# A change to a kernel

A Trainium2 kernel in Tile for eight cores. Each change is traced through the code before it is run; then its result is given, and at the end why.

## The inputs

From the reference program:

~~~python
D_MODEL = 1024
BATCH = 1
SEQ = 512
DEPTH = 2
CHUNK = 64
N_MEM = 256
SB_HEADS = 8
SB_HEAD_DIM = 64
SB_WIDTH = SB_HEADS * SB_HEAD_DIM
SB_BLOCK = 128
CV_WIDTH = D_MODEL // 2
CV_KERNEL = 31
SC_WIDTH = D_MODEL // 2
SC_KERNEL = 3
N_BRANCH = 3
OFF_SB = 0
OFF_CV = OFF_SB + 3 * SB_WIDTH
OFF_SC = OFF_CV + 2 * CV_WIDTH
OFF_GATE = OFF_SC + 3 * SC_WIDTH
IN_WIDTH = OFF_GATE + N_BRANCH * D_MODEL
XA_HEADS = 4
XA_HEAD_DIM = D_MODEL // XA_HEADS
PEER_HEADS = 8
N_KEYS = 128
N_EXPERTS = N_KEYS * N_KEYS
PEER_KEY_DIM = 128
PEER_TOPK = 16
PEER_BLOCK = 128
kernel_name = "hybrid_sb_conformer_shortconv_peer_block"
_drawn_inputs = setup_float32
def setup_float32(seed: int = 0) -> dict:
    key = jax.random.key(0)
    ks = jax.random.split(key, 24)
    f32 = jnp.float32
    nrm = lambda k, shape, s: jax.random.normal(k, shape, f32) * s
    gain = lambda k, shape: 1.0 + 0.01 * jax.random.normal(k, shape, f32)
    L, D = DEPTH, D_MODEL
    return {
        "x": jax.random.normal(ks[0], (BATCH, SEQ, D), f32),
        "mem": jax.random.normal(ks[1], (BATCH, N_MEM, D), f32),
        "norm_mix_g": gain(ks[2], (L, D)),
        "w_in": nrm(ks[3], (L, D, IN_WIDTH), D ** -0.5),
        "conv_dw_w": nrm(ks[4], (L, CV_KERNEL, CV_WIDTH), CV_KERNEL ** -0.5),
        "conv_dw_b": nrm(ks[5], (L, CV_WIDTH), 0.01),
        "conv_ln_g": gain(ks[6], (L, CV_WIDTH)),
        "conv_ln_b": nrm(ks[7], (L, CV_WIDTH), 0.01),
        "sc_w": nrm(ks[8], (L, SC_KERNEL, SC_WIDTH), SC_KERNEL ** -0.5),
        "w_branch": nrm(ks[9], (L, N_BRANCH, SB_WIDTH, D), SB_WIDTH ** -0.5),
        "b_gate": nrm(ks[10], (L, N_BRANCH * D), 0.01),
        "w_out": nrm(ks[11], (L, D, D), D ** -0.5),
        "norm_xa_g": gain(ks[12], (L, D)),
        "norm_mem_g": gain(ks[13], (L, D)),
        "xa_wq": nrm(ks[14], (L, D, D), D ** -0.5),
        "xa_wkv": nrm(ks[15], (L, D, 2 * D), D ** -0.5),
        "xa_wo": nrm(ks[16], (L, D, D), D ** -0.5),
        "norm_ffn_g": gain(ks[17], (L, D)),
        "peer_wq": nrm(ks[18], (L, D, PEER_HEADS * 2 * PEER_KEY_DIM), D ** -0.5),
        "peer_keys": nrm(ks[19], (L, PEER_HEADS, 2, N_KEYS, PEER_KEY_DIM), PEER_KEY_DIM ** -0.5),
        "peer_u": nrm(ks[20], (L, N_EXPERTS, D), D ** -0.5),
        "peer_v": nrm(ks[21], (L, N_EXPERTS, D), PEER_HEADS ** -0.5),
        "final_g": gain(ks[22], (D,)),
    }
def setup_float32(seed=0):
    import zlib
    import numpy as np
    out = dict(_drawn_inputs(seed))
    spreads = {}
    factors = {'conv_ln_g': 3.082,
     'conv_ln_b': 3.306,
     'b_gate': 3.616,
     'norm_xa_g': 5.547,
     'norm_mem_g': 4.755,
     'final_g': 31.926,
     'norm_ffn_g': 3.615}
    for name, (base, spread) in spreads.items():
        noise = np.random.default_rng([zlib.crc32(name.encode()), seed]).standard_normal(out[name].shape)
        drawn = base * np.exp(spread * noise) if base else spread * noise
        out[name] = __import__('jax').numpy.asarray(drawn.astype(out[name].dtype))
    for name, factor in factors.items():
        out[name] = (out[name] * factor).astype(out[name].dtype)
    return out
def setup_inputs():
    return {k: jnp.asarray(v).astype(jnp.bfloat16) for k, v in setup_float32(0).items()}
~~~

## The kernel

This version passes the check below. Parts that the changes do not touch are left out, as marked.

~~~python
# ... lines 1 to 4 stand in the diff
    tile_mesh_allgather_device,
    tile_mesh_alltoall_device,
    tile_mesh_reducescatter_device,
)
F32 = mybir.dt.float32
BF = mybir.dt.bfloat16
I32 = mybir.dt.int32
FH = mybir.dt.float16
# ... lines 13 to 15 left out
RG = [list(range(8))]
# ... lines 17 to 29 left out
def kernel(tc, ins, outs):
    nc = tc.nc
    V, S, G, PE, SY = nc.vector, nc.scalar, nc.gpsimd, nc.tensor, nc.sync
    es = contextlib.ExitStack()
    with es:
        sb = es.enter_context(tc.tile_pool(name="sb", bufs=1))
# ... lines 36 to 50 stand in the diff
            [
                np.eye(128, dtype=np.float32),
                -(i128[:, None] >= i128[None, :]).astype(np.float32),
                -np.ones((128, 128), np.float32),
                lt,
                (1.0 - lt) * np.float32(-1e30),
                np.full((128, 128), 1.0 / 1024, np.float32),
                np.full((128, 128), 1.0 / 512, np.float32),
# ... lines 59 to 87 stand in the diff
        for nm, rows in (("norm_mix_g", 16), ("norm_xa_g", 16), ("norm_mem_g", 16), ("norm_ffn_g", 16),
                         ("conv_ln_g", 8), ("conv_ln_b", 8), ("b_gate", 6), ("final_g", 8)):
            src = ins[nm]
            if nm == "final_g":
# ... lines 92 to 116 stand in the diff
            w = T([128, 8, 1024], BF, tag)
# ... lines 118 to 128 stand in the diff
            W["wm", l] = load_wm(l)
            W["wg", l] = load_wg(l)
        def load_mix(l):
# ... lines 132 to 153 stand in the diff
        a0 = prow_at["conv_ln_g"]
        V.tensor_scalar(hcol[:, :], pcol[:, a0:a0 + 22], 0.5, None, ALU.mult)
        def gcol(nm, l):
            o = prow_at[nm] + 8 * l
            return pcol[:, o:o + 8]
        I2 = T([128, 64], F32, "I2")
        V.tensor_tensor(I2[:, :], ident[:, 0:64], ident[:, 64:128], ALU.add)
        def build_diag(l):
            w2 = T([128, 18], F32, "w2")
            V.memset(w2[:, :], 0.0)
            S.mul(w2[0:64, 0:16], ccol[0:64, l * 31:l * 31 + 16], 0.5)
            S.mul(w2[64:128, 0:15], ccol[64:128, l * 31 + 16:l * 31 + 31], 0.5)
            o = 62 + 3 * l
            S.copy(w2[0:64, 16:17], ccol[0:64, o:o + 1])
            S.copy(w2[64:128, 16:17], ccol[64:128, o + 1:o + 2])
            S.copy(w2[0:64, 17:18], ccol[0:64, o + 2:o + 3])
            dg = T([128, 18, 64], FH, "dg")
            V.tensor_tensor(dg[:, :, :], bc(I2[:, :].unsqueeze(1), (128, 18, 64)),
# ... lines 172 to 178 stand in the diff
        def rms(gc, out, lo=None):
            sq = T([128, 8, 64], BF, "b1", 3)
            S.activation(sq[:, :, :], hT[:, :, :], AF.Square)
            hg = T([128, 8, 64], F32, "f2", 3)
            V.tensor_tensor(hg[:, :, :], hT[:, :, :], bc(gc.unsqueeze(2), (128, 8, 64)), ALU.mult)
            ms = PS([128, 64])
# ... lines 185 to 254 stand in the diff
            qT = MZ[0:64, 2560:3072]
# ... lines 256 to 301 stand in the diff
            S.activation(th[:, :], p_c[64:128, :], AF.Tanh, scale=0.5)
            ub = YG[:, 3072:3614]
            V.memset(ub[0:64, 0:30], 0.0)
            V.memset(ub[64:128, 0:14], 0.0)
# ... lines 306 to 315 stand in the diff
            S.copy(xs[64:128, :], p_x[:, :])
            p_b = PS()
            proj(p_b[:, :], wm, 320, 448)
            S.copy(xs[0:64, :], p_b[0:64, :])
            sbuf_ = T([128, 514], FH, "scb")
            V.memset(sbuf_[0:64, 0:2], 0.0)
            V.memset(sbuf_[64:128, 0:1], 0.0)
# ... lines 323 to 351 stand in the diff
                PE.matmul(p_m[:, :], lhsT=onesC, rhs=uc[:, a, :], start=a == 0, stop=a == 3)
            mean = T([128, 64], F32, "mse", 2)
            S.copy(mean[:, :], p_m[:, :])
            xc = T([128, 4, 64], F32, "f2", 3)
            V.tensor_tensor(xc[:, :, :], uc, bc(mean[:, :].unsqueeze(1), (128, 4, 64)), ALU.subtract)
            xq = T([128, 4, 64], BF, "b1", 3)
            V.tensor_tensor(xq[:, :, :], xc[:, :, :], xc[:, :, :], ALU.mult)
            p_q = PS([128, 64])
# ... lines 360 to 367 stand in the diff
            tt = T([128, 4, 64], F32, "f2", 3)
# ... lines 369 to 377 stand in the diff
                        PE.matmul(p_p[:, d, :], lhsT=wsl, rhs=Yc[:, a, n, :], start=a == 0, stop=a == 3)
# ... lines 379 to 401 stand in the diff
            w = W["wq", l]
            p_q = PS([128, 8, 64])
            for d in range(8):
                for k in range(16):
                    PE.matmul(p_q[:, d, :], lhsT=w[:, k // 2, d * 128:(d + 1) * 128], rhs=(hn, hl)[k % 2][:, k // 2, :],
                              start=k == 0, stop=k == 15)
            q = T([128, 8, 64], FH, "b1", 3)
            S.mul(q[:, :, :], p_q[:, :, :], 1.0 / 16)
# ... lines 410 to 420 left out
            V.reduce_max(nmx[:, :], p_s[:, :, :], axis=AX.X)
            V.tensor_scalar(nmx[:, :], nmx[:, :], -1.0, None, ALU.mult)
            ssum = T([128, 2], F32, "ssum")
            ex = T([128, 2, 256], F32, "f2", 3)
            for hh in range(2):
                S.activation(ex[:, hh, :], p_s[:, hh, :], AF.Exp, bias=nmx[:, hh:hh + 1], accum_out=ssum[:, hh:hh + 1])
            V.reciprocal(ssum[:, :], ssum[:, :])
# ... lines 428 to 434 stand in the diff
            aT = T([128, 4, 128], FH, "b1", 3)
            V.tensor_copy(aT[:, :, :], p_t[:, :, :])
            p_o = PS([128, 8, 64])
            for hd in range(4):
                hp, hh = hd // 2, hd % 2
                for cb in range(2):
                    for mb in range(2):
                        PE.matmul(p_o[:, 2 * hd + cb, :],
# ... lines 443 to 445 left out
            S.copy(o[:, :, :], p_o[:, :, :])
            dense(W["wo", l], o, 1.0)
            dump(f"hxa{l}", hT[:, :, :])
        def load_u(l):
            W["u", l] = [load_rows(ins["peer_u"], l, g, f"UV{g}") for g in range(4)]
        def load_v(l):
            W["v", l] = [load_rows(ins["peer_v"], l, g, f"UV{g}") for g in range(4)]
# ... lines 453 to 473 stand in the diff
                if e % 2:
                    V.tensor_copy(dst, p_t[:, :, :])
                else:
                    S.copy(dst, p_t[:, :, :])
            W["UT", l] = UT
# ... lines 479 to 485 stand in the diff
            W["kT", l] = kT
        SEGS = ((0, 1, 16, 0), (1, 2, 8, 16), (3, 2, 4, 32), (5, 11, 2, 40))
        NC_ = 62
        def peer(l):
            hn = T([128, 8, 64], FH, "b1", 3)
            rms(gcol("norm_ffn_g", l), hn[:, :, :])
            HF = T([128, 8, 8, 64], FH, "HF")
# ... lines 493 to 498 left out
            for b in range(2):
                p_q = PS([128, 8, 64])
# ... lines 501 to 506 left out
            ks = []
            for hf in range(2):
# ... lines 509 to 561 left out
                V.tensor_tensor(g3[:, 0, :].rearrange("p (a n) -> p a n", a=2), ge[:, :, :],
                                bc(gs[:, :].unsqueeze(2), (128, 2, 16)), ALU.mult)
                gT = T([128, 3, 32], F32, "gT")
                V.transpose(out=gT[:, :, :].rearrange("p a n -> p (a n)"), in_=g3[:, :, :].rearrange("p a n -> p (a n)"))
                gb = T([128, 3, 32], FH, "gb", 2)
                V.tensor_copy(gb[:, :, :], gT[:, :, :])
                dump(f"gb{l}{hf}", gb[:, :, :])
                ks.append(gb)
# ... lines 570 to 616 stand in the diff
                            zv = Z[e // 8][:, e % 8, :].rearrange("p (s t) -> p s t", t=64)[:, :, 32 * hf:32 * hf + 32]
                            PE.matmul(p_y[:, j, :], lhsT=Vt[e // 4][:, e % 4, d * 128:(d + 1) * 128], rhs=zv,
                                      start=e == 0, stop=e == 15)
                    dst = YS[:, hf, :].rearrange("p (s d t) -> p s d t", s=8, t=32)[:, :, 2 * db:2 * db + 2, :]
                    src = p_y[:, :, :].rearrange("p d (s t) -> p s d t", t=32)
                    if db % 2:
                        V.tensor_copy(dst, src)
                    else:
                        S.copy(dst, src)
                tile_mesh_reducescatter_device(tc, yr[:, hf, :], YS[:, hf, :].rearrange("p (s f) -> p s f", s=8),
                                               "R p S f -> S p f", replica_groups=RG)
# ... lines 628 to 650 stand in the diff
        V.tensor_copy(fs[:, :], p_f[:, :, :].rearrange("p a b -> p (a b)"))
        FA = T([128, 8, 512], BF, "HF")
        tile_mesh_allgather_device(tc, FA[:, :, :], fs[:, :], "R p f -> S p R f", replica_groups=RG)
        for hh in range(2):
            SY.dma_start(out=outs[0][0, :, hh * 512:(hh + 1) * 512].rearrange("(s t) d -> t s d", t=64),
                         in_=FA[64 * hh:64 * hh + 64, :, :])
~~~

## The check

Each version is built for the chip and then run in the instruction-level simulator with its race detector on. The run must end, and the outputs must be finite and agree with the reference within bounds. A version can fail by a data race, a semaphore race, a deadlock, NaN or inf, wrong values, a read of memory that it has not written, or a refusal by the build. The simulator fills memory that was never written with NaN and refuses most reads of bytes that still belong to an earlier tile. Tile gives a tile its slot at its first write; tiles of one tag take their slots in the order in which the code first writes them, while other ready work may be reordered; a deadlock over slots is found when the kernel is built.

## Change 1, to the kernel above

~~~diff
--- before.py
+++ after.py
@@ -1,4 +1,5 @@
 import contextlib
+import ml_dtypes
 import numpy as np
 from concourse import bass, mybir
 from concourse.kernels.custom_comms.mesh import (
@@ -36,15 +37,28 @@
         pp = es.enter_context(tc.tile_pool(name="pp", bufs=1, space=bass.MemoryType.PSUM))
         def T(shape, dt, tag, bufs=None):
             return sb.tile(shape, dt, name=tag, tag=tag, bufs=bufs)
-        def PS(shape=(128, 512), dt=F32, tag="ps", bufs=6):
-            return pp.tile(list(shape), dt, name=tag, tag=tag, bufs=bufs)
+        NB = {"ps": 2, "z": 4, "tp": 2}
+        def PS(shape=(128, 512), dt=F32, tag="ps", bufs=None):
+            return pp.tile(list(shape), dt, name=tag, tag=tag, bufs=NB[tag])
+        DEP = mybir.DependencyInfo(mybir.DependencyClass.Sync, mybir.DependencyReason.DATA)
+        flight = []
+        gates = []
+        def ld(out, in_, depth=3):
+            i = SY.dma_start(out=out, in_=in_).ins
+            if len(flight) >= depth:
+                tc.add_manual_dep(i, flight[-depth].name, DEP, reason="pace")
+            for g in gates:
+                tc.add_manual_dep(i, g.name, DEP, reason="gate")
+            gates.clear()
+            flight.append(i)
+        def gate(i):
+            gates.append(i.ins)
         def dump(name, ap):
             if DUMP is not None:
                 d = nc.dram_tensor("dbg_" + name, list(ap.shape), ap.dtype, kind="ExternalOutput")
                 nc.sync.dma_start(out=d[tuple(slice(None) for _ in ap.shape)], in_=ap)
         def bc(ap, shape):
             return ap.to_broadcast(list(shape))
-        pid = SY.partition_id()
         i128 = np.arange(128)
         lt = (i128[:, None] < i128[None, :]).astype(np.float32)
         cst = np.concatenate(
@@ -59,29 +73,41 @@
             ],
             axis=1,
         ).astype(np.float32)
-        cst_d = nc.inline_tensor(cst, name="cst")
+        cst_d = nc.inline_tensor(cst.astype(ml_dtypes.bfloat16), name="cst")
+        xin = T([64, 1024], BF, "f2", 3)
+        SY.dma_start(out=xin[:, :], in_=ins["x"][0, :, :])
         cons = T([128, 7, 128], BF, "cons")
-        G.dma_start(out=cons[:, :, :], in_=cst_d[:, :].rearrange("p (a b) -> p a b", b=128))
+        S.dma_start(out=cons[:, :, :], in_=cst_d[:, :].rearrange("p (a b) -> p a b", b=128))
         ident, ntri, nones, mask01, mbias, onesD, onesC = (cons[:, i, :] for i in range(7))
         identf = T([128, 128], F32, "Yc")
         V.tensor_copy(identf[:, :], ident)
         identh = T([128, 128], FH, "identh")
         V.tensor_copy(identh[:, :], ident)
-        sel_np = np.zeros((8, 128, 2), np.float32)
-        sel_np[:4, :, 0] = 1.0
-        sel_np[4:, :, 1] = 1.0
-        sel_d = nc.inline_tensor(sel_np, name="sel")
-        sel = T([128, 2], F32, "sel")
-        SY.dma_start(out=sel[:, :], in_=sel_d[bass.ds(pid, 1), :, :].rearrange("o p c -> (o p) c"))
         iota_i = T([128, 128], I32, "iota_i")
         G.iota(iota_i[:, :], [[1, 128]], base=0, channel_multiplier=0)
         iotaE = T([128, 128, 16], BF, "iotaE")
         G.iota(iotaE[:, :, :], [[1, 128], [0, 16]], base=0, channel_multiplier=0,
                allow_small_or_imprecise_dtypes=True)
-        mhalf = T([128, 64], F32, "mhalf")
-        V.memset(mhalf[:, :], -0.5)
-        xin = T([64, 1024], BF, "f2", 3)
-        SY.dma_start(out=xin[:, :], in_=ins["x"][0, :, :])
+        MAGIC = float(0x5F1FFFF9)
+        RC = 0.703952253
+        def rsq(out, src, scale, eps):
+            shp = list(out.shape)
+            m = T(shp, F32, "rsm")
+            y = T(shp, F32, "rsy")
+            t = T(shp, F32, "rst")
+            m, y, t = (v[tuple(slice(None) for _ in shp)] for v in (m, y, t))
+            if scale is None:
+                V.tensor_scalar(m, src, eps, None, ALU.add)
+            else:
+                V.tensor_scalar(m, src, scale, eps, ALU.mult, ALU.add)
+            V.tensor_scalar(t.bitcast(I32), m.bitcast(I32), 1, None, ALU.logical_shift_right)
+            V.tensor_scalar(y.bitcast(I32), t.bitcast(I32), -1.0, MAGIC, ALU.mult, ALU.add)
+            V.tensor_tensor(t, y, y, ALU.mult)
+            V.scalar_tensor_tensor(t, t, -1.0, m, ALU.mult, ALU.mult)
+            V.scalar_tensor_tensor(y, t, 2.38924456, y, ALU.add, ALU.mult)
+            V.tensor_tensor(t, y, y, ALU.mult)
+            V.scalar_tensor_tensor(t, t, -0.5 * RC ** 3, m, ALU.mult, ALU.mult)
+            V.scalar_tensor_tensor(out, t, 1.5 * RC, y, ALU.add, ALU.mult)
         prow = T([94, 128], BF, "cand")
         r = 0
         prow_at = {}
@@ -92,25 +118,32 @@
                 v = src[:].rearrange("(k p) -> k p", p=128)
             else:
                 v = src[:, :].rearrange("l (k p) -> (l k) p", p=128)
-            SY.dma_start(out=prow[r:r + rows, :], in_=v)
+            (SY if nm == "norm_mix_g" else S).dma_start(out=prow[r:r + rows, :], in_=v)
             prow_at[nm] = r
             r += rows
         crow = T([70, 128], BF, "cand2")
         for hf in range(2):
             cs = slice(hf * 64, hf * 64 + 64)
-            SY.dma_start(out=crow[0:62, cs], in_=ins["conv_dw_w"][:, :, :].rearrange("l k c -> (l k) c"))
-            SY.dma_start(out=crow[62:68, cs], in_=ins["sc_w"][:, :, :].rearrange("l k c -> (l k) c"))
-            SY.dma_start(out=crow[68:70, cs], in_=ins["conv_dw_b"][:, :])
+            S.dma_start(out=crow[0:62, cs], in_=ins["conv_dw_w"][:, :, :].rearrange("l k c -> (l k) c"))
+            S.dma_start(out=crow[62:68, cs], in_=ins["sc_w"][:, :, :].rearrange("l k c -> (l k) c"))
+            S.dma_start(out=crow[68:70, cs], in_=ins["conv_dw_b"][:, :])
+        pid = SY.partition_id()
+        sel_np = np.zeros((8, 128, 2), np.float32)
+        sel_np[:4, :, 0] = 1.0
+        sel_np[4:, :, 1] = 1.0
+        sel_d = nc.inline_tensor(sel_np, name="sel")
+        sel = T([128, 2], F32, "sel")
+        SY.dma_start(out=sel[:, :], in_=sel_d[bass.ds(pid, 1), :, :].rearrange("o p c -> (o p) c"))
         def load_wm(l):
             wm = T([128, 8, 512], BF, "wm")
             wsrc = ins["w_in"][l, :, 0:4096].rearrange("(k p) (g c) -> k p g c", p=128, c=512)
             for k in range(8):
-                SY.dma_start(out=wm[:, k, :].rearrange("p (g c) -> p g c", c=64),
-                             in_=wsrc[k][:, :, bass.ds(pid * 64, 64)])
+                ld(out=wm[:, k, :].rearrange("p (g c) -> p g c", c=64),
+                             in_=wsrc[k][:, :, bass.ds(pid * 64, 64)], depth=8)
             return wm
         def load_wg(l):
             wg = T([128, 8, 384], BF, "wg")
-            SY.dma_start(out=wg[:, :, :],
+            ld(out=wg[:, :, :],
                          in_=ins["w_in"][l, :, 4096:7168].rearrange("(k p) c -> p k c", p=128)[:, :, bass.ds(pid * 384, 384)])
             return wg
         def load_sq(src, tag, parts=2):
@@ -118,11 +151,11 @@
             v = src.rearrange("(k p) c -> p k c", p=128)
             st = 8 // parts
             for i in range(parts):
-                SY.dma_start(out=w[:, i * st:(i + 1) * st, :], in_=v[:, i * st:(i + 1) * st, :])
+                ld(out=w[:, i * st:(i + 1) * st, :], in_=v[:, i * st:(i + 1) * st, :])
             return w
         def load_rows(dram, l, g, tag):
             t = T([128, 4, 1024], BF, tag)
-            SY.dma_start(out=t[:, :, :], in_=dram[l, g * 512:(g + 1) * 512, :].rearrange("(a p) d -> p a d", p=128))
+            ld(out=t[:, :, :], in_=dram[l, g * 512:(g + 1) * 512, :].rearrange("(a p) d -> p a d", p=128))
             return t
         W = {}
         def load_first(l):
@@ -132,22 +165,21 @@
             wb = ins["w_branch"]
             w01 = T([128, 8, 1024], BF, "R0")
             for n in range(2):
-                SY.dma_start(out=w01[:, n * 4:n * 4 + 4, :], in_=wb[l, n, :, :].rearrange("(a p) d -> p a d", p=128))
+                ld(out=w01[:, n * 4:n * 4 + 4, :], in_=wb[l, n, :, :].rearrange("(a p) d -> p a d", p=128))
             w2 = T([128, 4, 1024], BF, "R1")
-            SY.dma_start(out=w2[:, :, :], in_=wb[l, 2, :, :].rearrange("(a p) d -> p a d", p=128))
+            ld(out=w2[:, :, :], in_=wb[l, 2, :, :].rearrange("(a p) d -> p a d", p=128))
             W["wbr", l] = (w01, w2)
             W["wout", l] = load_sq(ins["w_out"][l, :, :], "R2")
         def load_xa(l):
             W["wq", l] = load_sq(ins["xa_wq"][l, :, :], "R3")
             W["wo", l] = load_sq(ins["xa_wo"][l, :, :], "R4")
         load_first(0)
-        load_mix(0)
         pcol = T([128, 94], F32, "pcol")
-        pt = PS([128, 94], BF, "tp", 2)
+        pt = PS([128, 94], BF, "tp")
         PE.transpose(pt[:, :], prow[:, :], ident[0:94, 0:94])
         V.tensor_copy(pcol[:, :], pt[:, :])
         ccol = T([128, 70], F32, "ccol")
-        pt = PS([128, 70], BF, "tp", 2)
+        pt = PS([128, 70], BF, "tp")
         PE.transpose(pt[:, :], crow[:, :], ident[0:70, 0:70])
         V.tensor_copy(ccol[:, :], pt[:, :])
         hcol = T([128, 22], F32, "hcol")
@@ -172,7 +204,7 @@
                             bc(w2[:, :].unsqueeze(2), (128, 18, 64)), ALU.mult)
             return dg
         hT = T([128, 8, 64], F32, "hT")
-        px = PS([128, 8, 64], BF, "tp", 2)
+        px = PS([128, 8, 64], BF, "tp")
         for k in range(8):
             PE.transpose(px[:, k, :], xin[:, k * 128:(k + 1) * 128], ident[0:64, 0:64])
         V.tensor_copy(hT[:, :, :], px[:, :, :])
@@ -185,70 +217,73 @@
             for k in range(8):
                 PE.matmul(ms[:, :], lhsT=onesD, rhs=sq[:, k, :], start=k == 0, stop=k == 7)
             mse = T([128, 64], F32, "mse", 2)
-            V.tensor_scalar(mse[:, :], ms[:, :], 1e-6, None, ALU.add)
-            G.tensor_tensor(mse[:, :], mse[:, :], mhalf[:, :], ALU.pow)
+            rsq(mse[:, :], ms[:, :], None, 1e-6)
             if lo is None:
                 V.tensor_tensor(out, hg[:, :, :], bc(mse[:, :].unsqueeze(1), (128, 8, 64)), ALU.mult)
             else:
                 V.tensor_tensor(hg[:, :, :], hg[:, :, :], bc(mse[:, :].unsqueeze(1), (128, 8, 64)), ALU.mult)
                 S.copy(out, hg[:, :, :])
                 V.tensor_tensor(lo, hg[:, :, :], out, ALU.subtract)
-        mraw = T([128, 2, 1024], BF, "UT1")
-        mnat = T([128, 2, 1024], F32, "UT0")
-        SY.dma_start(out=mraw[:, :, :], in_=ins["mem"][0, :, :].rearrange("(a p) d -> p a d", p=128))
-        wkv = T([128, 2, 8, 256], BF, "UT3")
-        for l in range(2):
-            SY.dma_start(out=wkv[:, l, :, :], in_=ins["xa_wkv"][l, :, :].rearrange("(k p) c -> p k c", p=128))
-        mnT = T([128, 2, 8, 256], FH, "UT2")
-        mnL = T([128, 2, 8, 256], FH, "HF")
-        mss = T([128, 2], F32, "mss")
-        mjunk = T([128, 1024], BF, "f2", 3)
-        for a in range(2):
-            S.activation(mjunk[:, :], mraw[:, a, :], AF.Square, accum_out=mss[:, a:a + 1])
-        V.tensor_scalar(mss[:, :], mss[:, :], 1.0 / 1024, 1e-6, ALU.mult, ALU.add)
-        G.tensor_tensor(mss[:, :], mss[:, :], mhalf[:, 0:2], ALU.pow)
-        for a in range(2):
-            V.tensor_scalar(mnat[:, a, :], mraw[:, a, :], mss[:, a:a + 1], None, ALU.mult)
-        for k2 in range(4):
-            pm = PS([128, 2, 256], F32, "tp", 2)
-            for j in range(2):
-                for a in range(2):
-                    PE.transpose(pm[:, j, a * 128:(a + 1) * 128],
-                                 mnat[:, a, (2 * k2 + j) * 128:(2 * k2 + j + 1) * 128], identf[:, :])
+        KVs = T([128, 2, 2, 512], FH, "KVs")
+        MEM = {}
+        def mem_load():
+            mraw = T([128, 2, 1024], BF, "UT1")
+            mnat = T([128, 2, 1024], F32, "UT0")
+            ld(out=mraw[:, :, :], in_=ins["mem"][0, :, :].rearrange("(a p) d -> p a d", p=128))
+            wkv = T([128, 2, 8, 256], BF, "UT3")
             for l in range(2):
-                mg32 = T([128, 2, 256], F32, "f2", 3)
-                V.tensor_tensor(mg32[:, :, :], pm[:, :, :],
-                                bc(gcol("norm_mem_g", l)[:, 2 * k2:2 * k2 + 2].unsqueeze(2), (128, 2, 256)), ALU.mult)
-                S.copy(mnT[:, l, 2 * k2:2 * k2 + 2, :], mg32[:, :, :])
-                V.tensor_tensor(mnL[:, l, 2 * k2:2 * k2 + 2, :], mg32[:, :, :], mnT[:, l, 2 * k2:2 * k2 + 2, :], ALU.subtract)
-        KVs = T([128, 2, 2, 512], FH, "KVs")
-        for l in range(2):
-            pk = PS([128, 2, 256])
-            for cb in range(2):
-                for k in range(16):
-                    m = (mnT, mnL)[k // 8]
-                    PE.matmul(pk[:, cb, :], lhsT=wkv[:, l, k % 8, cb * 128:(cb + 1) * 128], rhs=m[:, l, k % 8, :],
-                              start=k == 0, stop=k == 15)
-            pv = PS([128, 2, 256])
-            for mb in range(2):
-                for k in range(16):
-                    m = (mnT, mnL)[k // 8]
-                    PE.matmul(pv[:, mb, :], lhsT=m[:, l, k % 8, mb * 128:(mb + 1) * 128], rhs=wkv[:, l, k % 8, :],
-                              start=k == 0, stop=k == 15)
-            tk = T([128, 512], F32, "f2", 3)
-            V.tensor_scalar(tk[:, :], pk[:, :, :].rearrange("p a b -> p (a b)"), sel[:, 0:1], None, ALU.mult)
-            V.scalar_tensor_tensor(tk[:, :], pv[:, :, :].rearrange("p a b -> p (a b)"), sel[:, 1:2], tk[:, :],
-                                   ALU.mult, ALU.add)
-            S.copy(KVs[:, l, 0, :], tk[:, :])
-            V.tensor_tensor(KVs[:, l, 1, :], tk[:, :], KVs[:, l, 0, :], ALU.subtract)
-        def mixer(l):
+                ld(out=wkv[:, l, :, :], in_=ins["xa_wkv"][l, :, :].rearrange("(k p) c -> p k c", p=128))
+            MEM["t"] = (mraw, mnat, wkv)
+        def mem_kv():
+            mraw, mnat, wkv = MEM["t"]
+            mnT = T([128, 2, 8, 256], FH, "UT2")
+            mnL = T([128, 2, 8, 256], FH, "HF")
+            mss = T([128, 2], F32, "mss")
+            mjunk = T([128, 1024], BF, "f2", 3)
+            for a in range(2):
+                S.activation(mjunk[:, :], mraw[:, a, :], AF.Square, accum_out=mss[:, a:a + 1])
+            rsq(mss[:, :], mss[:, :], 1.0 / 1024, 1e-6)
+            for a in range(2):
+                V.tensor_scalar(mnat[:, a, :], mraw[:, a, :], mss[:, a:a + 1], None, ALU.mult)
+            for k2 in range(4):
+                pm = PS([128, 2, 256], F32, "tp")
+                for j in range(2):
+                    for a in range(2):
+                        PE.transpose(pm[:, j, a * 128:(a + 1) * 128],
+                                     mnat[:, a, (2 * k2 + j) * 128:(2 * k2 + j + 1) * 128], identf[:, :])
+                for l in range(2):
+                    mg32 = T([128, 2, 256], F32, "f2", 3)
+                    V.tensor_tensor(mg32[:, :, :], pm[:, :, :],
+                                    bc(gcol("norm_mem_g", l)[:, 2 * k2:2 * k2 + 2].unsqueeze(2), (128, 2, 256)), ALU.mult)
+                    S.copy(mnT[:, l, 2 * k2:2 * k2 + 2, :], mg32[:, :, :])
+                    V.tensor_tensor(mnL[:, l, 2 * k2:2 * k2 + 2, :], mg32[:, :, :], mnT[:, l, 2 * k2:2 * k2 + 2, :], ALU.subtract)
+            for l in range(2):
+                pk = PS([128, 2, 256], F32, "tp")
+                for cb in range(2):
+                    for k in range(16):
+                        m = (mnT, mnL)[k // 8]
+                        PE.matmul(pk[:, cb, :], lhsT=wkv[:, l, k % 8, cb * 128:(cb + 1) * 128], rhs=m[:, l, k % 8, :],
+                                  start=k == 0, stop=k == 15)
+                pv = PS([128, 2, 256], F32, "tp")
+                for mb in range(2):
+                    for k in range(16):
+                        m = (mnT, mnL)[k // 8]
+                        PE.matmul(pv[:, mb, :], lhsT=m[:, l, k % 8, mb * 128:(mb + 1) * 128], rhs=wkv[:, l, k % 8, :],
+                                  start=k == 0, stop=k == 15)
+                tk = T([128, 512], F32, "f2", 3)
+                V.tensor_scalar(tk[:, :], pk[:, :, :].rearrange("p a b -> p (a b)"), sel[:, 0:1], None, ALU.mult)
+                V.scalar_tensor_tensor(tk[:, :], pv[:, :, :].rearrange("p a b -> p (a b)"), sel[:, 1:2], tk[:, :],
+                                       ALU.mult, ALU.add)
+                S.copy(KVs[:, l, 0, :], tk[:, :])
+                V.tensor_tensor(KVs[:, l, 1, :], tk[:, :], KVs[:, l, 0, :], ALU.subtract)
+        def mixer(l, filler=None):
             wm, wg = W["wm", l], W["wg", l]
-            dg = build_diag(l)
             xn = T([128, 8, 64], FH, "b1", 3)
             rms(gcol("norm_mix_g", l), xn[:, :, :])
             X = T([128, 8, 8, 64], FH, "ZA")
             tile_mesh_allgather_device(tc, X[:, :, :, :].rearrange("p s k t -> p s (k t)"),
                                        xn[:, :, :].rearrange("p k t -> p (k t)"), "R p f -> S p R f", replica_groups=RG)
+            dg = build_diag(l)
             MZ = T([128, 4096], FH, "ZB")
             sp = MZ[:, 0:1280]
             at = MZ[:, 1280:2560]
@@ -256,46 +291,40 @@
             kT = MZ[0:64, 3072:3584]
             vS = MZ[:, 3584:3840]
             YG = T([128, 4096], FH, "HF")
-            Y = YG[0:64, 0:1536].rearrange("p (s n t) -> p s n t", s=8, n=3)
+            Y12 = YG[0:64, 0:1024].rearrange("p (s n t) -> p s n t", s=8, n=2)
+            Y0 = YG[0:64, 1024:1536].rearrange("p (s t) -> p s t", s=8)
+            Y12r = YG[64:128, 0:1024]
+            Y0r = YG[64:128, 1024:1536]
             GT = YG[:, 1536:3072].rearrange("p (s n t) -> p s n t", s=8, n=3)
             def proj(ps, w, lo, hi):
+                r = None
                 for k in range(8):
-                    PE.matmul(ps, lhsT=w[:, k, lo:hi], rhs=X[:, :, k, :], start=k == 0, stop=k == 7)
+                    i = PE.matmul(ps, lhsT=w[:, k, lo:hi], rhs=X[:, :, k, :], start=k == 0, stop=k == 7)
+                    r = r or i
+                return r
             p_qk = PS()
-            proj(p_qk[:, :], wm, 0, 128)
+            first = proj(p_qk[:, :], wm, 0, 128)
             S.mul(qT, p_qk[0:64, :], 0.125)
             V.tensor_copy(kT, p_qk[64:128, :])
+            gate(first)
+            if l == 0:
+                mem_load()
+                load_mix(0)
+                load_u(0)
+                load_xa(0)
+            else:
+                load_u(1)
             zs = []
             for i in range(4):
-                z = PS()
+                z = PS(tag="z")
                 PE.matmul(z[:, 128 * i:512], lhsT=kT[:, 128 * i:128 * i + 128], rhs=qT[:, 128 * i:512],
                           start=True, stop=False, skip_group_check=True)
                 zs.append(z)
             offs = [0, 512, 896, 1152]
-            for i in range(4):
+            for i in (3, 2, 1, 0):
                 n = 512 - 128 * i
                 S.activation(sp[:, offs[i]:offs[i] + n], zs[i][:, 128 * i:512], AF.Softplus)
                 V.tensor_tensor(sp[:, offs[i]:offs[i] + 128], sp[:, offs[i]:offs[i] + 128], mask01, ALU.mult)
-            p_v = PS([128, 4, 64])
-            for st in range(8):
-                for k in range(8):
-                    PE.matmul(p_v[64 * (st % 2):64 * (st % 2) + 64, st // 2, :], lhsT=X[:, st, k, :], rhs=wm[:, k, 128:192],
-                              start=k == 0, stop=k == 7)
-            V.tensor_copy(vS, p_v[:, :, :].rearrange("p a b -> p (a b)"))
-            for i in range(4):
-                PE.matmul(zs[i][:, 128 * i:128 * i + 128], lhsT=ident, rhs=mbias, start=False, stop=False,
-                          skip_group_check=True)
-                PE.matmul(zs[i][:, 128 * i:512], lhsT=ntri, rhs=sp[:, offs[i]:offs[i] + 512 - 128 * i],
-                          start=False, stop=i == 3, skip_group_check=True)
-                for j in range(i + 1, 4):
-                    PE.matmul(zs[i][:, 128 * j:512], lhsT=nones, rhs=sp[:, offs[j]:offs[j] + 512 - 128 * j],
-                              start=False, stop=j == 3, skip_group_check=True)
-                S.activation(at[:, offs[i]:offs[i] + 512 - 128 * i], zs[i][:, 128 * i:512], AF.Exp)
-            p_o = PS([64, 512])
-            for i in range(4):
-                PE.matmul(p_o[:, 128 * i:512], lhsT=vS[:, 64 * i:64 * i + 64], rhs=at[:, offs[i]:offs[i] + 512 - 128 * i],
-                          start=i == 0, stop=i == 3, skip_group_check=True)
-            V.tensor_copy(Y[:, :, 0, :], p_o[:, :].rearrange("p (s t) -> p s t", t=64))
             p_c = PS()
             proj(p_c[:, :], wm, 192, 320)
             th = T([64, 512], F32, "f2", 3)
@@ -306,10 +335,6 @@
             V.memset(ub[64:128, 526:528], 0.0)
             V.scalar_tensor_tensor(ub[0:64, 30:542], th[:, :], 1.0, p_c[0:64, :], ALU.add, ALU.mult)
             V.tensor_copy(ub[64:128, 14:526], ub[0:64, 30:542])
-            p_u = PS([64, 512])
-            for kk in range(16):
-                PE.matmul(p_u[:, :], lhsT=dg[:, kk, :], rhs=ub[:, kk:kk + 512], start=kk == 0, stop=kk == 15)
-            V.tensor_scalar(Y[:, :, 1, :], p_u[:, :].rearrange("p (s t) -> p s t", t=64), ccol[0:64, 68 + l:69 + l], None, ALU.add)
             p_x = PS([64, 512])
             proj(p_x[:, :], wm, 448, 512)
             xs = T([128, 512], FH, "b1", 3)
@@ -323,29 +348,56 @@
             V.memset(sbuf_[64:128, 513:514], 0.0)
             V.tensor_tensor(sbuf_[64:128, 1:513], xs[64:128, :], p_b[64:128, :], ALU.mult)
             V.tensor_copy(sbuf_[0:64, 2:514], sbuf_[64:128, 1:513])
+            p_u = PS([64, 512])
+            for kk in range(16):
+                PE.matmul(p_u[:, :], lhsT=dg[:, kk, :], rhs=ub[:, kk:kk + 512], start=kk == 0, stop=kk == 15)
+            V.tensor_scalar(Y12[:, :, 0, :], p_u[:, :].rearrange("p (s t) -> p s t", t=64), ccol[0:64, 68 + l:69 + l], None, ALU.add)
             p_s = PS([64, 512])
             PE.matmul(p_s[:, :], lhsT=dg[:, 16, :], rhs=sbuf_[:, 0:512], start=True, stop=False)
             PE.matmul(p_s[:, :], lhsT=dg[:, 17, :], rhs=sbuf_[:, 2:514], start=False, stop=True)
-            V.tensor_tensor(Y[:, :, 2, :], xs[0:64, :].rearrange("p (s t) -> p s t", t=64),
+            V.tensor_tensor(Y12[:, :, 1, :], xs[0:64, :].rearrange("p (s t) -> p s t", t=64),
                             p_s[:, :].rearrange("p (s t) -> p s t", t=64), ALU.mult)
+            tile_mesh_alltoall_device(tc, Y12r.rearrange("p (s f) -> p s f", s=8),
+                                      YG[0:64, 0:1024].rearrange("p (s f) -> p s f", s=8), replica_groups=RG)
+            p_v = PS([128, 4, 64])
+            for st in range(8):
+                for k in range(8):
+                    PE.matmul(p_v[64 * (st % 2):64 * (st % 2) + 64, st // 2, :], lhsT=X[:, st, k, :], rhs=wm[:, k, 128:192],
+                              start=k == 0, stop=k == 7)
+            V.tensor_copy(vS, p_v[:, :, :].rearrange("p a b -> p (a b)"))
+            for i in (3, 2, 1, 0):
+                PE.matmul(zs[i][:, 128 * i:128 * i + 128], lhsT=ident, rhs=mbias, start=False, stop=False,
+                          skip_group_check=True)
+                PE.matmul(zs[i][:, 128 * i:512], lhsT=ntri, rhs=sp[:, offs[i]:offs[i] + 512 - 128 * i],
+                          start=False, stop=i == 3, skip_group_check=True)
+                for j in range(i + 1, 4):
+                    PE.matmul(zs[i][:, 128 * j:512], lhsT=nones, rhs=sp[:, offs[j]:offs[j] + 512 - 128 * j],
+                              start=False, stop=j == 3, skip_group_check=True)
+                S.activation(at[:, offs[i]:offs[i] + 512 - 128 * i], zs[i][:, 128 * i:512], AF.Exp)
             for j in range(3):
                 p_g = PS()
                 proj(p_g[:, :], wg, j * 128, j * 128 + 128)
                 S.activation(GT[:, :, j, :], p_g[:, :].rearrange("p (s t) -> p s t", t=64), AF.Tanh,
                              bias=hcol[:, 16 + 3 * l + j:17 + 3 * l + j], scale=0.5)
-            YGr = T([128, 3072], FH, "wg")
-            Yr = YGr[0:64, 0:1536]
-            GTr = YGr[:, 1536:3072]
+            p_o = PS([64, 512])
+            for i in range(4):
+                PE.matmul(p_o[:, 128 * i:512], lhsT=vS[:, 64 * i:64 * i + 64], rhs=at[:, offs[i]:offs[i] + 512 - 128 * i],
+                          start=i == 0, stop=i == 3, skip_group_check=True)
+            V.tensor_copy(Y0, p_o[:, :].rearrange("p (s t) -> p s t", t=64))
+            GTf = T([128, 1536], FH, "wg")
+            GTr = GTf[:, :]
+            tile_mesh_alltoall_device(tc, Y0r.rearrange("p (s f) -> p s f", s=8),
+                                      YG[0:64, 1024:1536].rearrange("p (s f) -> p s f", s=8), replica_groups=RG)
             tile_mesh_alltoall_device(tc, GTr.rearrange("p (s f) -> p s f", s=8),
                                       YG[:, 1536:3072].rearrange("p (s f) -> p s f", s=8), replica_groups=RG)
-            tile_mesh_alltoall_device(tc, Yr.rearrange("p (s f) -> p s f", s=8),
-                                      YG[0:64, 0:1536].rearrange("p (s f) -> p s f", s=8), replica_groups=RG)
-            dump(f"Y{l}", YG[0:64, 0:1536])
-            dump(f"G{l}", YG[:, 1536:3072])
-            Yv = Yr.rearrange("p (a two n t) -> p a two n t", two=2, n=3, t=64)
+            if filler is not None:
+                filler()
+            KVt = load_kv(l)
+            Yv = Y12r.rearrange("p (a two n t) -> p a two n t", two=2, n=2, t=64)
+            Yw = Y0r.rearrange("p (a two t) -> p a two t", two=2, t=64)
             Yc = T([128, 4, 3, 64], FH, "Yc")
-            V.tensor_copy(Yc[0:64, :, :, :], Yv[:, :, 0, :, :])
-            V.tensor_copy(Yc[64:128, :, :, :], Yv[:, :, 1, :, :])
+            for h2 in range(2):
+                V.tensor_copy(Yc[64 * h2:64 * h2 + 64, :, 1:3, :], Yv[:, :, h2, :, :])
             uc = Yc[:, :, 1, :]
             p_m = PS([128, 64])
             for a in range(4):
@@ -360,8 +412,7 @@
             for a in range(4):
                 PE.matmul(p_q[:, :], lhsT=onesC, rhs=xq[:, a, :], start=a == 0, stop=a == 3)
             rs = T([128, 64], F32, "mse", 2)
-            V.tensor_scalar(rs[:, :], p_q[:, :], 1e-5, None, ALU.add)
-            G.tensor_tensor(rs[:, :], rs[:, :], mhalf[:, :], ALU.pow)
+            rsq(rs[:, :], p_q[:, :], None, 1e-5)
             V.tensor_tensor(xc[:, :, :], xc[:, :, :], bc(hcol[:, 4 * l:4 * l + 4].unsqueeze(2), (128, 4, 64)), ALU.mult)
             V.tensor_tensor(xc[:, :, :], xc[:, :, :], bc(rs[:, :].unsqueeze(1), (128, 4, 64)), ALU.mult)
             V.tensor_tensor(xc[:, :, :], xc[:, :, :], bc(hcol[:, 8 + 4 * l:12 + 4 * l].unsqueeze(2), (128, 4, 64)), ALU.add)
@@ -369,9 +420,8 @@
             S.activation(tt[:, :, :], xc[:, :, :], AF.Tanh)
             V.scalar_tensor_tensor(uc, tt[:, :, :], 1.0, xc[:, :, :], ALU.add, ALU.mult)
             w01, w2 = W["wbr", l]
-            m = []
-            for n in (0, 2, 1):
-                p_p = PS([128, 8, 64])
+            def branch(n):
+                p_p = PS([128, 8, 64], tag="z")
                 for d in range(8):
                     for a in range(4):
                         wsl = w01[:, n * 4 + a, d * 128:(d + 1) * 128] if n < 2 else w2[:, a, d * 128:(d + 1) * 128]
@@ -379,23 +429,32 @@
                 mm = T([128, 512], F32, "f2", 3)
                 V.scalar_tensor_tensor(mm[:, :], GTr[:, n * 512:(n + 1) * 512], 1.0,
                                        p_p[:, :, :].rearrange("p a b -> p (a b)"), ALU.add, ALU.mult)
-                m.append(mm)
-            V.tensor_tensor(m[0][:, :], m[0][:, :], m[1][:, :], ALU.add)
+                return mm
+            m2 = branch(2)
+            m1 = branch(1)
+            V.tensor_tensor(m1[:, :], m1[:, :], m2[:, :], ALU.add)
+            for h2 in range(2):
+                V.tensor_copy(Yc[64 * h2:64 * h2 + 64, :, 0, :], Yw[:, :, h2, :])
+            m0 = branch(0)
             mg = T([128, 8, 64], FH, "b1", 3)
-            V.tensor_tensor(mg[:, :, :].rearrange("p a b -> p (a b)"), m[0][:, :], m[2][:, :], ALU.add)
+            V.tensor_tensor(mg[:, :, :].rearrange("p a b -> p (a b)"), m0[:, :], m1[:, :], ALU.add)
             dense(W["wout", l], mg, 0.5)
             dump(f"hmix{l}", hT[:, :, :])
+            return KVt
         def dense(w, act, scale):
             p_h = PS([128, 8, 64])
             for d in range(8):
                 for k in range(8):
                     PE.matmul(p_h[:, d, :], lhsT=w[:, k, d * 128:(d + 1) * 128], rhs=act[:, k, :], start=k == 0, stop=k == 7)
             V.scalar_tensor_tensor(hT[:, :, :], p_h[:, :, :], scale, hT[:, :, :], ALU.mult, ALU.add)
-        def xattn(l):
+        def load_kv(l):
             KV = T([128, 8, 512], FH, "ZB")
             tile_mesh_allgather_device(tc, KV[:, :, :], KVs[:, l, 0, :], "R p f -> S p R f", replica_groups=RG)
             KL = T([128, 8, 512], FH, "ZA")
             tile_mesh_allgather_device(tc, KL[:, :, :], KVs[:, l, 1, :], "R p f -> S p R f", replica_groups=RG)
+            return KV, KL
+        def xattn(l, KVt):
+            KV, KL = KVt
             hn = T([128, 8, 64], FH, "b1", 3)
             hl = T([128, 8, 64], FH, "b1", 3)
             rms(gcol("norm_xa_g", l), hn[:, :, :], hl[:, :, :])
@@ -428,7 +487,7 @@
             a = T([128, 2, 256], FH, "b1", 3)
             for hh in range(2):
                 V.tensor_scalar(a[:, hh, :], ex[:, hh, :], ssum[:, hh:hh + 1], None, ALU.mult)
-            p_t = PS([128, 4, 128], FH, "tp", 2)
+            p_t = PS([128, 4, 128], FH)
             for hh in range(2):
                 for mb in range(2):
                     PE.transpose(p_t[:, 2 * hh + mb, :], a[:, hh, mb * 128:(mb + 1) * 128], identh[:, :])
@@ -453,21 +512,21 @@
         def load_peer(l):
             kk2 = T([128, 2, 16, 128], BF, "R1")
             kraw = kk2[:, 0, :, :]
-            SY.dma_start(out=kraw[:, :, :], in_=ins["peer_keys"][l, :, :, :, :].rearrange("h q n c -> n (h q) c"))
+            ld(out=kraw[:, :, :], in_=ins["peer_keys"][l, :, :, :, :].rearrange("h q n c -> n (h q) c"))
             W["kraw", l] = kk2
             wp = ins["peer_wq"][l, :, :].rearrange("(k p) c -> p k c", p=128)
             res = []
             for i, tag in enumerate(("R0", "R2")):
                 t = T([128, 8, 1024], BF, tag)
                 for j in range(2):
-                    SY.dma_start(out=t[:, 4 * j:4 * j + 4, :], in_=wp[:, 4 * j:4 * j + 4, i * 1024:(i + 1) * 1024])
+                    ld(out=t[:, 4 * j:4 * j + 4, :], in_=wp[:, 4 * j:4 * j + 4, i * 1024:(i + 1) * 1024])
                 res.append(t)
             W["pwq", l] = res
         def trans_u(l):
             UT = [T([128, 8, 512], BF, f"UT{g}") for g in range(4)]
             for e in range(16):
                 raw = W["u", l][e // 4]
-                p_t = PS([128, 8, 128], BF, "tp", 2)
+                p_t = PS([128, 8, 128], BF, "tp")
                 for k in range(8):
                     PE.transpose(p_t[:, k, :], raw[:, e % 4, k * 128:(k + 1) * 128], ident)
                 dst = UT[e // 4][:, :, (e % 4) * 128:(e % 4 + 1) * 128]
@@ -479,7 +538,7 @@
         def trans_k(l):
             kT = W["kraw", l][:, 1, :, :]
             for hb in range(2):
-                p_t = PS([128, 8, 128], BF, "tp", 2)
+                p_t = PS([128, 8, 128], BF, "tp")
                 for j in range(8):
                     PE.transpose(p_t[:, j, :], W["kraw", l][:, 0, 8 * hb + j, :], ident)
                 V.tensor_copy(kT[:, 8 * hb:8 * hb + 8, :], p_t[:, :, :])
@@ -570,47 +629,47 @@
             UT = W["UT", l]
             Z = [T([128, 8, 512], FH, "ZA"), T([128, 8, 512], FH, "ZB")]
             for e in range(16):
-                p_a = PS()
+                p_a = PS(tag="z")
                 for k in range(8):
                     PE.matmul(p_a[:, :], lhsT=UT[e // 4][:, k, (e % 4) * 128:(e % 4 + 1) * 128], rhs=HF[:, :, k, :],
                               start=k == 0, stop=k == 7)
                 S.activation(Z[e // 8][:, e % 8, :], p_a[:, :], AF.Gelu)
-            OH = T([128, 2, 128, 16], FH, "UT0")
-            GS = T([128, 2, 2048], FH, "UT1")
-            GR = T([128, 2, 2048], FH, "UT2")
-            YS = T([128, 2, 2048], FH, "UT3")
-            yr = T([128, 2, 256], FH, "yr")
+            OH = [T([128, 2, 128, 16], FH, "UT0"), T([128, 2, 128, 16], FH, "UT1")]
+            GS = T([128, 2, 2048], FH, "UT2")
+            GR = [T([128, 2, 2048], FH, "UT3"), T([128, 2, 2048], FH, "HF")]
+            for q4 in range(4):
+                hf, qq = q4 // 2, q4 % 2
+                gb, oh = ks[hf], OH[qq]
+                tsl = slice(16 * qq, 16 * qq + 16)
+                for j in range(2):
+                    V.tensor_tensor(oh[:, j, :, :], iotaE[:, :, :], bc(gb[:, 1 + j, tsl].unsqueeze(1), (128, 128, 16)),
+                                    ALU.is_equal)
+                V.tensor_tensor(oh[:, 0, :, :], oh[:, 0, :, :], bc(gb[:, 0, tsl].unsqueeze(1), (128, 128, 16)), ALU.mult)
+                gsv = GS[:, qq, :].rearrange("p (e t) -> p e t", t=16)
+                for t4 in range(4):
+                    p_g = PS([128, 4, 128])
+                    for j in range(4):
+                        t = t4 * 4 + j
+                        PE.matmul(p_g[:, j, :], lhsT=oh[:, 1, :, t], rhs=oh[:, 0, :, t], start=True, stop=True)
+                    dst = gsv[:, :, t4 * 4:t4 * 4 + 4]
+                    src = p_g[:, :, :].rearrange("p t e -> p e t")
+                    if t4 % 2:
+                        V.tensor_copy(dst, src)
+                    else:
+                        S.copy(dst, src)
+                tile_mesh_alltoall_device(tc, GR[hf][:, qq, :].rearrange("p (s f) -> p s f", s=8),
+                                          GS[:, qq, :].rearrange("p (s f) -> p s f", s=8), replica_groups=RG)
+                grv = GR[hf][:, qq, :].rearrange("p (s e t) -> p e s t", s=8, t=16)
+                for ec in range(2):
+                    for e in range(8):
+                        zv = Z[ec][:, e, :].rearrange("p (s t) -> p s t", t=64)[:, :, 16 * q4:16 * q4 + 16]
+                        V.tensor_tensor(zv, zv, grv[:, ec * 8 + e, :, :], ALU.mult)
+            YS = T([128, 2, 2048], FH, "UT0")
+            yr = T([128, 2, 256], FH, "scb")
+            Vt = W["v", l]
             for hf in range(2):
-                gb = ks[hf]
-                for qq in range(2):
-                    tsl = slice(16 * qq, 16 * qq + 16)
-                    for j in range(2):
-                        V.tensor_tensor(OH[:, j, :, :], iotaE[:, :, :], bc(gb[:, 1 + j, tsl].unsqueeze(1), (128, 128, 16)),
-                                        ALU.is_equal)
-                    V.tensor_tensor(OH[:, 0, :, :], OH[:, 0, :, :], bc(gb[:, 0, tsl].unsqueeze(1), (128, 128, 16)), ALU.mult)
-                    gsv = GS[:, qq, :].rearrange("p (e t) -> p e t", t=16)
-                    for t4 in range(4):
-                        p_g = PS([128, 4, 128])
-                        for j in range(4):
-                            t = t4 * 4 + j
-                            PE.matmul(p_g[:, j, :], lhsT=OH[:, 1, :, t], rhs=OH[:, 0, :, t], start=True, stop=True)
-                        dst = gsv[:, :, t4 * 4:t4 * 4 + 4]
-                        src = p_g[:, :, :].rearrange("p t e -> p e t")
-                        if t4 % 2:
-                            V.tensor_copy(dst, src)
-                        else:
-                            S.copy(dst, src)
-                    tile_mesh_alltoall_device(tc, GR[:, qq, :].rearrange("p (s f) -> p s f", s=8),
-                                              GS[:, qq, :].rearrange("p (s f) -> p s f", s=8), replica_groups=RG)
-                    grv = GR[:, qq, :].rearrange("p (s e t) -> p e s t", s=8, t=16)
-                    for ec in range(4):
-                        zt = Z[ec // 2][:, (ec % 2) * 4:(ec % 2) * 4 + 4, :].rearrange("p e (s t) -> p e s t", t=64)
-                        for e in range(4):
-                            zv = zt[:, e, :, 32 * hf + 16 * qq:32 * hf + 16 * qq + 16]
-                            V.tensor_tensor(zv, zv, grv[:, ec * 4 + e, :, :], ALU.mult)
-                Vt = W["v", l]
                 for db in range(4):
-                    p_y = PS([128, 2, 256])
+                    p_y = PS([128, 2, 256], tag="z")
                     for j in range(2):
                         d = 2 * db + j
                         for e in range(16):
@@ -628,23 +687,26 @@
                 hv = hT[:, :, 32 * hf:32 * hf + 32]
                 V.tensor_tensor(hv, hv, yr[:, hf, :].rearrange("p (d t) -> p d t", t=32), ALU.add)
             dump(f"hffn{l}", hT[:, :, :])
-        for l in range(2):
-            load_xa(l)
-            load_u(l)
-            mixer(l)
-            load_peer(l)
-            xattn(l)
-            trans_u(l)
-            load_v(l)
-            trans_k(l)
-            peer(l)
-            if l == 0:
-                load_first(1)
-                load_mix(1)
+        KV0 = mixer(0, mem_kv)
+        load_peer(0)
+        xattn(0, KV0)
+        trans_u(0)
+        load_v(0)
+        trans_k(0)
+        peer(0)
+        load_first(1)
+        load_mix(1)
+        load_xa(1)
+        KV1 = mixer(1, lambda: trans_u(1))
+        load_peer(1)
+        load_v(1)
+        xattn(1, KV1)
+        trans_k(1)
+        peer(1)
         fn = T([128, 8, 64], BF, "b1", 3)
         o = prow_at["final_g"]
         rms(pcol[:, o:o + 8], fn[:, :, :])
-        p_f = PS([128, 4, 128], BF, "tp", 2)
+        p_f = PS([128, 4, 128], BF, "tp")
         for k in range(8):
             PE.transpose(p_f[64 * (k // 4):64 * (k // 4) + 64, k % 4, :], fn[:, k, :], ident)
         fs = T([128, 512], BF, "b1", 3)
~~~

### Trace

1. The diff, in order.
   - `PS` takes its count from `NB`: ps 2, z 4, tp 2. This makes 8 PSUM banks.
   - `ld`, `gate`, `flight` and `gates` pace the SY loads with manual Sync edges.
   - `cst` becomes bf16 and is loaded on S; `xin`, `pid` and `sel` move; `mhalf` goes.
   - `rsq` replaces the G `pow`, with tags rsm, rsy, rst.
   - The memory block becomes `mem_load` (UT1, UT0, UT3) and `mem_kv` (UT2, HF, f2, tp, Yc through `identf`).
   - `mixer` gains `filler`. Received Y now lies in `YG[64:128, ...]` (tag HF). Loads, collectives and branches are reordered, and four score tiles plus the branch tiles use z.
   - `load_kv` is split out of `xattn`; `p_t` there moves to ps.
   - `peer` uses two `OH`, two `GR`, `YS` on UT0 and `yr` on scb.
   - The layer loop is unrolled, with `mem_kv` and `trans_u(1)` as fillers.

2. PSUM sizes. `[128, 2, 256]` F32 is 2048 bytes, and `[128, 8, 128]` BF is 2048 bytes. 2 + 4 + 2 = 8 banks at 2 KiB per partition, exactly the 8 that the Trainium skill's PSUM page gives. It fits.

3. `ld` pacing. Does an edge point forward? `flight[-depth]` is always an earlier load, and `gate(first)` names the first matmul of `p_qk`. That matmul needs `wm` and `X`, whose loads come before the gate. In layer 0 the first gated load is `mraw`; nothing before it needs `mraw`. No cycle here.

4. `rsq`. Each output is written before it is read: m, then t, then y. Multiplying t by -1.0 and adding MAGIC goes through fp32, and near 2^30 the rounding step is 64 to 128 integer units. Relative to 2^23 mantissa units that is about 1e-5 in the seed, which the polynomial steps tolerate. In place on `mss`, `src` is read only in the first op. Closed.

5. Score tiles. Four z tiles live from the first matmul to Exp. Branch tiles come after, and `S.activation(at[...])` frees each z slot. `p_c`, `p_x`, `p_b`, `p_u`, `p_s`, `p_v` pass through two ps slots, and each one's readers stand before the third next first write. No stall seen.

6. Tag HF in mixer(0). It has `bufs=1`, from `tile_pool(name="sb", bufs=1)`. `YG = T([128, 4096], FH, "HF")` is first written by `V.memset(ub[0:64, 0:30], 0.0)`. `filler()` then runs `mem_kv`, where `mnL = T([128, 2, 8, 256], FH, "HF")` asks for the same single slot. When is YG free? Its readers include the alltoalls, but also `Yv = Y12r...` and `Yw = Y0r...`, which are views of `YG[64:128, ...]`. They are consumed by `V.tensor_copy(Yc[64 * h2:64 * h2 + 64, :, 1:3, :], Yv[...])` and `V.tensor_copy(Yc[..., :, 0, :], Yw[...])`. Both stand after the filler. So the first mnL write waits for four copies that the code places later.

7. Could those copies simply be hoisted, since other ready work may be reordered? Their sources need only the two Y alltoalls, which do not depend on mnL. Their destination is `Yc = T([128, 4, 3, 64], FH, "Yc")`, also with one slot. That slot was taken early by `identf = T([128, 128], F32, "Yc")`, written by `V.tensor_copy(identf[:, :], ident)`. `identf` is read in `mem_kv` by `PE.transpose(pm[...], mnat[...], identf[:, :])` for k2 = 0 to 3. So Yc gets its slot only after the sixteenth transpose, the last one of k2 = 3.

8. Can all four k2 rounds of transposes finish without mnL? Tag tp has 2 slots and f2 has 3. By then `th` has been read and `mjunk` is done, so all three f2 slots can be free.
   - k2=0: pm0 takes tp slot 0. mg32(0,0) and mg32(0,1) take f2 slots 0 and 1. pm0 is then fully read and freed. `S.copy` to mnT runs, but `V.tensor_tensor(mnL..., mg32..., ...)` is blocked, so neither mg32 is released.
   - k2=1: pm1 takes tp slot 1. mg32(1,0) takes f2 slot 2. mg32(1,1) finds no slot, so pm1 keeps a pending reader.
   - k2=2: pm2 takes the freed tp slot 0 and its transposes run. Its mg32 tiles stand behind mg32(1,1) in f2 order.
   - k2=3: pm3 needs pm1 or pm2 released; neither is. The last four transposes never become ready, and identf stays live.

9. The cycle closes. The mnL first write waits on YG's release. That waits on the copies into Yc, which wait on identf's release. That waits on the k2=3 transposes, which wait on a tp slot held through mg32(1,1), which waits for an f2 slot, released only by a mnL write. Does a line break it? No other tile frees HF, Yc has no `bufs` argument, and f2's later users come after the mg32 tiles in order. It does not depend on the schedule. In the earlier code the memory block ran wholly before `mixer`, so mnL preceded YG in HF and identf was finished before Yc.

10. Remaining places. `load_kv` writes ZB after `MZ` has its last read in `p_o`, and ZA after `X` has its last read in the `wg` projections; both precede it. `GTf` on wg follows the last `proj` with `wg`. `trans_u(1)` as filler uses only UT tags and tp, with `ident` and no HF or Yc, so mixer(1) has no such loop. In `peer`, `GR[1]` on HF follows the last use of `HF` by `p_a`, and `YS` on UT0 follows `OH[0]`. These are in order. The left-out lines of `peer` and `xattn` could not free the slots above, since they come later.

11. Weighing. The forecast is a slot deadlock in mixer(0) with `mem_kv` as filler, found while the kernel is scheduled at build time, before any value or race is met. Nothing else found precedes it.

Verdict before the run: it deadlocks (chance of passing: 3 in 100).

### Result

The version deadlocked.

~~~text
concourse.bass_interp.DeadlockException: Deadlock detected!
Tile R1_915 (needed by I-916, InstDMACopy from kernel.py::47) is waiting for a slot of tag 'R1' (without tag= or offset=, a tile's tag is its name) of pool 'sb' (bufs=1); all of that tag's slots are held by R1_234.
Tile R0_917 (needed by I-918, InstDMACopy from kernel.py::47) is waiting for a slot of tag 'R0' (without tag= or offset=, a tile's tag is its name) of pool 'sb' (bufs=1); all of that tag's slots are held by R0_231.
Tile tp_532 (needed by I-533, InstMatmult from kernel.py::252) is waiting for a slot of tag 'tp' (without tag= or offset=, a tile's tag is its name) of pool 'pp' (bufs=2); all of that tag's slots are held by tp_506, tp_519.
Tile HF_474 (needed by I-501, InstTensorTensor from kernel.py::259) is waiting for a slot of tag 'HF' (without tag= or offset=, a tile's tag is its name) of pool 'sb' (bufs=1); all of that tag's slots are held by HF_213.
Tile f2_515 (needed by I-516, InstTensorTensor from kernel.py::256) is waiting for a slot of tag 'f2' (without tag= or offset=, a tile's tag is its name) of pool 'sb' (bufs=3); all of that tag's slots are held by f2_498, f2_502, f2_511.
Tile Yc_701 (needed by I-702, InstTensorCopy from kernel.py::400) is waiting for a slot of tag 'Yc' (without tag= or offset=, a tile's tag is its name) of pool 'sb' (bufs=1); all of that tag's slots are held by Yc_104.
If the tiles on a line above must be live at the same time, raise bufs= for their tag or give some of them another tag.
Core 0, ins I-517, InstTensorCopy from kernel.py::258 deadlocked waiting for instruction I-516, InstTensorTensor from kernel.py::256 to complete in instruction I-517
Core 0, ins I-518, InstTensorTensor from kernel.py::259 deadlocked waiting for instruction I-516, InstTensorTensor from kernel.py::256 to complete in instruction I-518
[cut]
~~~

## Trying a fix

Step 9 found this cycle: `HF_474` is `mnL` waiting on `HF_213`, `YG`; `Yc_701` waits on `Yc_104`, `identf`; `tp_532` and `f2_515` are the blocked transposes and `mg32`. `mnL` needs 8192 bytes that never wait on `Yc`: tag `wm`, whose last reader is `p_v`.

~~~diff
--- before.py
+++ after.py
@@ -238,5 +238,5 @@
             mraw, mnat, wkv = MEM["t"]
             mnT = T([128, 2, 8, 256], FH, "UT2")
-            mnL = T([128, 2, 8, 256], FH, "HF")
+            mnL = T([128, 2, 8, 256], FH, "wm")
             mss = T([128, 2], F32, "mss")
             mjunk = T([128, 1024], BF, "f2", 3)
~~~

`mnL` now follows layer 0's `wm`, whose five projections all precede the filler and need nothing from it. The `mg32` tiles then free f2 and tp, `identf` ends and `Yc` gets its slot. Both tiles hold 8192 bytes, so the space total is unchanged, and `load_first(1)` takes the tag only later. What remains is a hidden second fault, likely in left-out lines of `peer` that must live on two ps slots, or a race in the reordered collectives. Chance of passing: 77 in 100.

The patched version passed the check.

The pass bears out that moving `mnL` off HF cures the deadlock, and that the two later faults feared in the forecast do not show; its word on `peer` was a guess at left-out lines. The patched version was not run on a chip. The `mnL` writes now wait for `p_v`'s reads of `wm`. `identf` still holds Yc, so the Yc copies wait for the last transposes; a tag of its own would end that.

## Why change 1 failed

A tile waits while all of its tag's slots are held, until one of the holders is released, and reordering cannot help where each of those releases depends on the waiting tile. The message names waiting tiles and the tiles that hold their slots. Before the change the memory block stood wholly before `mixer`: `mnL` had left HF before `YG` was written, and `identf` had left Yc before the copies. With `mem_kv` as the filler of layer 0, `mnL` comes after `YG` in HF. In Yc the order stays, `identf` before the tile `Yc`, and the last reads of `identf` stand behind `mnL` writes as before, but `mnL` now waits for the copies into `Yc` that release `YG`. The R1 and R0 waits are `load_peer` behind the branch weights, which are consequences.

On a chip. The build stops while the instructions are being ordered, so no program exists and nothing reaches a chip.

The trace in hindsight. Steps 6 to 9 decided it, and they hold. The message confirms their chain, and the patched version, which cuts it at one edge, passed.

Step 5's "each one's readers stand before the third next first write" is true but tests too late a tile. With `"ps": 2` a slot is needed again by the second tile after it. For `p_c` that is `p_b`, and the order still holds.

Step 10 is false in "uses only UT tags and tp": `trans_u(1)` also reads the UV tiles through `W["u", l]`. Its point, no HF or Yc, stands. Its remark on left-out lines holds, since `xattn` and `peer` are called after `mixer(0)`. The values and races behind the deadlock, which the first run did not reach, passed the check in the patched version.

To carry over. When a block is moved into the middle of another function, follow each tag it uses, whatever its number of slots. Where a tile that holds a slot the block needs is still to be read after the block, check whether that reader waits, for data or for a slot of its own, on something that the block can do only once it has the slot. A later reader that waits on nothing of the kind, manual edges included, is only a wait, not a deadlock.
